# PSUM re-plan: a PSUM-resident copy of the h1 tile for the expert dot products, with the front-end stages moved onto the remaining banks

A Trainium2 kernel in raw Bass, reviewed for correctness before it was run.

## The reference

~~~python
import jax, jax.numpy as jnp
from jax import lax
import numpy as np
D_MODEL = 1024
BATCH = 1
SEQ = 1024
DEPTH = 1
N_HEADS = 8
QK_NOPE_DIM = 64
QK_ROPE_DIM = 32
QK_DIM = QK_NOPE_DIM + QK_ROPE_DIM
V_DIM = 64
Q_LORA = 256
KV_LORA = 256
ROPE_THETA = 10000.0
Q_BLOCK = 128
F_GROUPS = 4
F_GROUP_DIM = 128
F_DIM = F_GROUPS * F_GROUP_DIM
N_BRANCH = 2
IN_DIM = Q_LORA + KV_LORA + QK_ROPE_DIM + F_DIM + N_BRANCH * D_MODEL
SPLITS = (Q_LORA, Q_LORA + KV_LORA, Q_LORA + KV_LORA + QK_ROPE_DIM, Q_LORA + KV_LORA + QK_ROPE_DIM + F_DIM)
PEER_HEADS = 8
PEER_NKEYS = 128
PEER_EXPERTS = PEER_NKEYS * PEER_NKEYS
PEER_QDIM = 256
PEER_HALF = PEER_QDIM // 2
PEER_TOPK = 16
PEER_CHUNK = 128
DN_ALPHA = (2.0 * DEPTH) ** 0.25
DN_BETA = (8.0 * DEPTH) ** -0.25
LN_EPS = 1e-5
RMS_EPS = 1e-6
kernel_name = "hybrid_mla_fnet_peer_deepnorm_encoder"
def layer_norm(x, g, b):
    xf = x.astype(jnp.float32)
    mu = jnp.mean(xf, axis=-1, keepdims=True)
    var = jnp.mean(jnp.square(xf - mu), axis=-1, keepdims=True)
    y = (xf - mu) * lax.rsqrt(var + LN_EPS) * g.astype(jnp.float32) + b.astype(jnp.float32)
    return y.astype(x.dtype)
def rms_norm(x, g):
    xf = x.astype(jnp.float32)
    y = xf * lax.rsqrt(jnp.mean(jnp.square(xf), axis=-1, keepdims=True) + RMS_EPS) * g.astype(jnp.float32)
    return y.astype(x.dtype)
def rotary_tables(seq_len):
    pos = jnp.arange(seq_len, dtype=jnp.float32)
    inv = 1.0 / (ROPE_THETA ** (jnp.arange(0, QK_ROPE_DIM, 2, dtype=jnp.float32) / QK_ROPE_DIM))
    ang = pos[:, None] * inv[None, :]
    return jnp.cos(ang), jnp.sin(ang)
def apply_rope(x, cos, sin):
    xf = x.astype(jnp.float32)
    half = QK_ROPE_DIM // 2
    x1, x2 = xf[..., :half], xf[..., half:]
    return jnp.concatenate([x1 * cos - x2 * sin, x2 * cos + x1 * sin], axis=-1).astype(x.dtype)
def mla_branch(c_q, c_kv, k_rope_raw, q_norm_g, kv_norm_g, w_uq, w_uk, w_uv, w_o_attn, cos, sin):
    B, S, _ = c_q.shape
    q = (rms_norm(c_q, q_norm_g) @ w_uq).reshape(B, S, N_HEADS, QK_DIM) * (QK_DIM ** -0.5)
    q_nope = q[..., :QK_NOPE_DIM]
    q_rope = apply_rope(q[..., QK_NOPE_DIM:], cos[None, :, None, :], sin[None, :, None, :])
    c = rms_norm(c_kv, kv_norm_g)
    k_nope = (c @ w_uk).reshape(B, S, N_HEADS, QK_NOPE_DIM)
    v = (c @ w_uv).reshape(B, S, N_HEADS, V_DIM)
    k_rope = apply_rope(k_rope_raw, cos[None], sin[None])
    nb = S // Q_BLOCK
    qn_blocks = q_nope.reshape(B, nb, Q_BLOCK, N_HEADS, QK_NOPE_DIM).transpose(1, 0, 2, 3, 4)
    qr_blocks = q_rope.reshape(B, nb, Q_BLOCK, N_HEADS, QK_ROPE_DIM).transpose(1, 0, 2, 3, 4)
    def attend(blk):
        qn, qr = blk
        s = (jnp.einsum('bqhd,bkhd->bhqk', qn, k_nope, preferred_element_type=jnp.float32)
             + jnp.einsum('bqhr,bkr->bhqk', qr, k_rope, preferred_element_type=jnp.float32))
        p = jax.nn.softmax(s, axis=-1).astype(v.dtype)
        return jnp.einsum('bhqk,bkhd->bqhd', p, v)
    o = lax.map(attend, (qn_blocks, qr_blocks))
    o = o.transpose(1, 0, 2, 3, 4).reshape(B, S, N_HEADS * V_DIM)
    return o @ w_o_attn
def fourier_branch(z, w_fourier):
    B, S, _ = z.shape
    zf = z.astype(jnp.float32).reshape(B, S, F_GROUPS, F_GROUP_DIM)
    y = jnp.fft.fft2(zf, axes=(1, 3), norm='ortho').real
    return y.astype(z.dtype).reshape(B, S, F_DIM) @ w_fourier
def peer(x, w_q, keys, w_u, w_v):
    B, S, D = x.shape
    T = B * S
    xt = x.reshape(T, D)
    q = (xt @ w_q).reshape(T, PEER_HEADS, 2, PEER_HALF)
    s_half = jnp.einsum('thcd,hcnd->thcn', q, keys, preferred_element_type=jnp.float32)
    sv, si = lax.top_k(s_half, PEER_TOPK)
    cand = (sv[:, :, 0, :, None] + sv[:, :, 1, None, :]).reshape(T, PEER_HEADS, PEER_TOPK * PEER_TOPK)
    cv, ci = lax.top_k(cand, PEER_TOPK)
    ia = jnp.take_along_axis(si[:, :, 0], ci // PEER_TOPK, axis=-1)
    ib = jnp.take_along_axis(si[:, :, 1], ci % PEER_TOPK, axis=-1)
    expert = (ia * PEER_NKEYS + ib).reshape(T, PEER_HEADS * PEER_TOPK)
    gate = jax.nn.softmax(cv, axis=-1).reshape(T, PEER_HEADS * PEER_TOPK)
    nc = T // PEER_CHUNK
    hk = PEER_HEADS * PEER_TOPK
    def run(blk):
        xc, ec, gc = blk
        u = jnp.take(w_u, ec, axis=0)
        h = jnp.einsum('cd,ced->ce', xc, u, preferred_element_type=jnp.float32)
        a = (jax.nn.gelu(h, approximate=False) * gc).astype(x.dtype)
        return jnp.einsum('ce,ced->cd', a, jnp.take(w_v, ec, axis=0))
    y = lax.map(run, (xt.reshape(nc, PEER_CHUNK, D), expert.reshape(nc, PEER_CHUNK, hk), gate.reshape(nc, PEER_CHUNK, hk)))
    return y.reshape(B, S, D)
def setup_inputs(seed: int = 0) -> dict:
    key = jax.random.key(seed)
    ks = jax.random.split(key, 24)
    f32 = jnp.float32
    def nrm(k, shape, scale):
        return jax.random.normal(k, shape, f32) * scale
    L = DEPTH
    return {
        'x': nrm(ks[0], (BATCH, SEQ, D_MODEL), 1.0),
        'ln0_g': 1.0 + nrm(ks[1], (D_MODEL,), 0.02),
        'ln0_b': nrm(ks[2], (D_MODEL,), 0.02),
        'w_in': nrm(ks[3], (L, D_MODEL, IN_DIM), D_MODEL ** -0.5),
        'b_in': nrm(ks[4], (L, IN_DIM), 0.02),
        'q_norm_g': 1.0 + nrm(ks[5], (L, Q_LORA), 0.02),
        'kv_norm_g': 1.0 + nrm(ks[6], (L, KV_LORA), 0.02),
        'w_uq': nrm(ks[7], (L, Q_LORA, N_HEADS * QK_DIM), Q_LORA ** -0.5),
        'w_uk': nrm(ks[8], (L, KV_LORA, N_HEADS * QK_NOPE_DIM), KV_LORA ** -0.5),
        'w_uv': nrm(ks[9], (L, KV_LORA, N_HEADS * V_DIM), DN_BETA * KV_LORA ** -0.5),
        'w_o_attn': nrm(ks[10], (L, N_HEADS * V_DIM, D_MODEL), (N_HEADS * V_DIM) ** -0.5),
        'w_fourier': nrm(ks[11], (L, F_DIM, D_MODEL), DN_BETA * F_DIM ** -0.5),
        'w_out': nrm(ks[12], (L, D_MODEL, D_MODEL), DN_BETA * D_MODEL ** -0.5),
        'b_out': nrm(ks[13], (L, D_MODEL), 0.02),
        'ln1_g': 1.0 + nrm(ks[14], (L, D_MODEL), 0.02),
        'ln1_b': nrm(ks[15], (L, D_MODEL), 0.02),
        'peer_w_q': nrm(ks[16], (L, D_MODEL, PEER_HEADS * PEER_QDIM), D_MODEL ** -0.5),
        'peer_keys': nrm(ks[17], (L, PEER_HEADS, 2, PEER_NKEYS, PEER_HALF), PEER_HALF ** -0.5),
        'peer_w_u': nrm(ks[18], (L, PEER_EXPERTS, D_MODEL), D_MODEL ** -0.5),
        'peer_w_v': nrm(ks[19], (L, PEER_EXPERTS, D_MODEL), DN_BETA),
        'ln2_g': 1.0 + nrm(ks[20], (L, D_MODEL), 0.02),
        'ln2_b': nrm(ks[21], (L, D_MODEL), 0.02),
    }
def reference(x, ln0_g, ln0_b, w_in, b_in, q_norm_g, kv_norm_g, w_uq, w_uk, w_uv, w_o_attn, w_fourier,
              w_out, b_out, ln1_g, ln1_b, peer_w_q, peer_keys, peer_w_u, peer_w_v, ln2_g, ln2_b):
    B, S, D = x.shape
    cos, sin = rotary_tables(S)
    h = layer_norm(x, ln0_g, ln0_b)
    for l in range(DEPTH):
        p = h @ w_in[l] + b_in[l]
        c_q, c_kv, k_r, z_f, g_logits = jnp.split(p, SPLITS, axis=-1)
        y_a = mla_branch(c_q, c_kv, k_r, q_norm_g[l], kv_norm_g[l], w_uq[l], w_uk[l], w_uv[l], w_o_attn[l], cos, sin)
        y_f = fourier_branch(z_f, w_fourier[l])
        g = jax.nn.sigmoid(g_logits.astype(jnp.float32)).astype(h.dtype).reshape(B, S, N_BRANCH, D)
        m = g[:, :, 0, :] * y_a + g[:, :, 1, :] * y_f
        h = layer_norm(DN_ALPHA * h + (m @ w_out[l] + b_out[l]), ln1_g[l], ln1_b[l])
        h = layer_norm(DN_ALPHA * h + peer(h, peer_w_q[l], peer_keys[l], peer_w_u[l], peer_w_v[l]), ln2_g[l], ln2_b[l])
    return h
_drawn_inputs = setup_inputs
def setup_inputs(seed=0):
    import zlib
    import numpy as np
    out = dict(_drawn_inputs(seed))
    spreads = {}
    factors = {'b_in': 3.416, 'q_norm_g': 8.0, 'kv_norm_g': 8.0, 'ln2_g': 2.958, 'ln2_b': 2.748}
    for name, (base, spread) in spreads.items():
        noise = np.random.default_rng([zlib.crc32(name.encode()), seed]).standard_normal(out[name].shape)
        drawn = base * np.exp(spread * noise) if base else spread * noise
        out[name] = __import__('jax').numpy.asarray(drawn.astype(out[name].dtype))
    for name, factor in factors.items():
        out[name] = (out[name] * factor).astype(out[name].dtype)
    return out
~~~

## The kernel before

This version passed the check below.

Parts that the change does not touch are left out, as marked.

~~~python
import math
from contextlib import ExitStack
import concourse.bass as bass
import numpy as np
from concourse import mybir
D = 1024
S = 1024
H, NOPE, ROPE, VD = 8, 64, 32, 64
QK = NOPE + ROPE
LORA = 256
FG, FD = 4, 128
PH, NK, HALF, TOPK = 8, 128, 128, 16
P = 128
ALPHA = 2.0 ** 0.25
LN_EPS, RMS_EPS = 1e-5, 1e-6
KD = D // P
TT = S // P
TILES = 2
GROUP = TILES * P
GROUPS = S // GROUP
SLOTS = PH * TOPK
STEPS = TILES * SLOTS
BATCH = 8
AHEAD = 12
LEAD = 64
PAIRS = PH // 2
PSLOTS = SLOTS // PAIRS
NU = NV = 4
NAV = 2
NW = 4
NDFT = 4
WQ0, WM0, WO0, WP0 = 0, 4, 4 + 3 * KD, 4 + 4 * KD
CHUNKS = WP0 + 2 * PH
NEG = -3.0e38
# ... lines 35 to 41 left out
IDS = 3
# ... lines 43 to 47 left out
def layer_program(nc, x, lnp, w_lat, w_z, w_kr, b_lat, b_zT, b_krT, gqkv, w_uk, w_uv, b_gate, wstream,
                  peer_keys, peer_u, peer_v, ident_in, dft_seq, dft_ch, rope_tab, iota_in, altern_in, out):
    fp32, i32, u32 = mybir.dt.float32, mybir.dt.int32, mybir.dt.uint32
    ALU, ACT, AX = mybir.AluOpType, mybir.ActivationFunctionType, mybir.AxisListType.X
    ctx = ExitStack()
    with ctx:
        def sb(name, shape, dt=fp32):
            return ctx.enter_context(nc.sbuf_tensor(name, shape, dt))
        def sem(name):
            return ctx.enter_context(nc.semaphore(name))
        hres_d = nc.dram_tensor("hres_spill", [S, D], fp32).ap()
        hT_d = nc.dram_tensor("hT_spill", [P, KD, S], fp32).ap()
        cqT_d = nc.dram_tensor("cqT_spill", [P, 2, S], fp32).ap()
        yT_d = nc.dram_tensor("yT_spill", [P, FG, S], fp32).ap()
        KT = sb("KT", [P, H, S])
        V = sb("V", [P, TT, H * VD])
# ... lines 64 to 111 left out
        s2_flat = S2[:, :, :, :].rearrange("p t c n -> p t (c n)")
        probs, probsT = s2_flat[:, 0, 0:S], s2_flat[:, 0, S:2 * S]
        mT = s2_flat[:, 0, :].rearrange("p (c t) -> p c t", c=KD)
        qT_g = hT_g
        onehot = sb("onehot", [P, PSLOTS, TOPK])
        hT_all = rows
# ... lines 118 to 127 left out
        h_t = KT[:, 3:5, :]
        hres_t = KT[:, 5:7, :]
        blat = KT[:, 7, 0:512]
        x_t = hT_g[:, :, :].rearrange("p a b -> p (a b)").rearrange("p (t d) -> p t d", t=2)
        c_t = V[:, 0:2, :]
        cqT_all = V[:, 4:8, :].rearrange("p a b -> p (a b)").rearrange("p (c t) -> p c t", c=2)
        ckvT_all = keysT[:, :, :].rearrange("p a b -> p (a b)").rearrange("p (c t) -> p c t", c=2)
        rope_all = yo[:, 0, :]
        keys_sb = hT_g[:, :, :].rearrange("p a b -> p (a b)").rearrange("p (c d) -> p c d", c=2 * PH)
        y_part = h1_peer
        rope_tmp = prod[:, :, :].rearrange("p a b -> p (a b)")
        zsum = rope_tmp.rearrange("p (g c) -> p g c", g=FG)
        def ps(name, n):
            return ctx.enter_context(nc.psum_tensor(name, [P, n], fp32))
        acc = ps("acc", D)
        fA, fB = ps("fA", 1024), ps("fB", 1024)
        m0, m1 = ps("m0", 512), ps("m1", 512)
        banks = (fA[:, 0:512], fA[:, 512:1024], fB[:, 0:512], fB[:, 512:1024])
        cos_part, sin_part = acc[:, 0:512], acc[:, 512:1024]
        consts_in, ln0_in = sem("consts_in"), sem("ln0_in")
        x_in = [sem(f"x_in{i}") for i in range(2)]
        w_lat_in, w_z_in, w_kv_in, rope_in, keys_in, ln_in = (
            sem(n) for n in ("w_lat_in", "w_z_in", "w_kv_in", "rope_in", "keys_in", "ln_in"))
        dft_in = [sem(f"dft_in{i}") for i in range(NDFT)]
        var0, std0, h0_done, hres_made, hres_sum, h0T_ps, h0T_sb = (sem(n) for n in ("var0", "std0", "h0_done", "hres_made", "hres_sum", "h0T_ps", "h0T_sb"))
        hres_out = [sem(f"hres_out{i}") for i in range(2)]
        lat_ps, lat_ms, lat_rms, lat_done, latT_ps, latT_sb = (
            sem(n) for n in ("lat_ps", "lat_ms", "lat_rms", "lat_done", "latT_ps", "latT_sb"))
        z_ps, z_sb, kr_ps, kr_sb, kr_all = (sem(n) for n in ("z_ps", "z_sb", "kr_ps", "kr_sb", "kr_all"))
        k_ps, k_sb, v_ps, v_sb = (sem(n) for n in ("k_ps", "k_sb", "v_ps", "v_sb"))
        zc_ps, dft_used, y_mid, y_done = (sem(n) for n in ("zc_ps", "dft_used", "y_mid", "y_done"))
        z_sum = sem("z_sum")
        zc_sb = [sem(f"zc_sb{i}") for i in range(2)]
# ... lines 161 to 164 left out
        w_free = sem("w_free")
        q_ps, q_nope, q_rope, scores_ps, row_max, probs_sb, probsT_ps, probsT_sb, pv_ps = (
            sem(n) for n in ("q_ps", "q_nope", "q_rope", "scores_ps", "row_max", "probs_sb", "probsT_ps",
                             "probsT_sb", "pv_ps"))
        o_done, oT_ps, oT_sb = (sem(n) for n in ("o_done", "oT_ps", "oT_sb"))
        gates_sb, m_done = sem("gates_sb"), sem("m_done")
# ... lines 171 to 182 left out
        def tok(t):
            return slice(t * P, (t + 1) * P)
        def positive(v):
            return not isinstance(v, int) or v > 0
        def slot_of(g, i):
            return (g + 1, i - STEPS) if i >= STEPS else (g, i)
# ... lines 189 to 225 left out
        def _(pool):
            pool.wait_ge(ln0_in, 64)
            for i in range(TT):
                pool.wait_ge(h0_done, i + 1)
                if i >= 2:
                    pool.wait_ge(hres_out[i % 2], 16 * (i // 2))
                nc.gpsimd.tensor_scalar(hres_t[:, i % 2, :], h_t[:, i % 2, :], ALPHA, None, ALU.mult).then_inc(hres_made, 1)
                pool.wait_ge(hres_made, i + 1)
                nc.gpsimd.tensor_tensor(hres_t[:, i % 2, :], hres_t[:, i % 2, :], ln0[:, 2, :], ALU.add).then_inc(hres_sum, 1)
            pool.wait_ge(kr_sb, 2)
            for h in range(1, H):
# ... lines 237 to 266 left out
        def _(pe):
            mm = nc.tensor.matmul
            def tr(out_, in_):
                return nc.tensor.transpose(out_, in_, ident[:, :])
            for _ in range(NAV):
# ... lines 272 to 315 left out
            for n in range(TT * FG):
# ... lines 317 to 321 left out
                if positive(n - 3):
                    pe.wait_ge(zc_sb[n % 2], n // 2 - 1)
                mm(banks[n % 4][:, 0:2 * FD], zT[:, g, tok(tt)], dftc, start=True, stop=True).then_inc(zc_ps, 1)
            pe.wait_ge(w_kv_in, 32)
            pe.wait_ge(kr_sb, 2)
# ... lines 327 to 353 left out
            for g in range(FG):
                last = mm(m0[:, g:g + 1], zsum[:, g, :], altern[:, 0:1], start=True, stop=True)
            last.then_inc(y_mid, 1)
            pe.wait_ge(y_mid, 2)
            def chunk(g, c):
                pe.wait_ge(w_in_s[c % NW], g * (16 * CHUNKS // NW) + 16 * (c // NW + 1))
                return wring[:, c % NW, :]
            def front(g, m):
                for u in range(TILES * H):
                    a = A0 + A_PERIOD * u
                    qt, h = divmod(u, H)
                    if m == a and qt == 0:
                        c0 = WQ0 + 2 * (h // 4)
                        if h == 0:
# ... lines 368 to 379 left out
                        for k in range(2):
                            last = mm(m0[:, 0:GROUP], wring[:, (c0 + k) % NW, o:o + P], cqT_g[:, k, :],
                                      start=k == 0, stop=k == 1)
                        last.then_inc(q_ps, 1)
                        if h % 4 == 3:
                            pe.drain().then_inc(w_free, 1)
                            pe.drain().then_inc(w_free, 1)
                    if m == a + 2:
                        if qt == 0:
                            pe.wait_ge(q_nope, g * H + h + 1)
                            pe.wait_ge(q_rope, g * H + h + 1)
                        if positive(g * TILES * H + u):
                            pe.wait_ge(probs_sb, g * TILES * H + u)
                        if u == 0:
                            if positive(g * TILES):
                                pe.wait_ge(h1T_sb, g * TILES)
                        for half in range(2):
                            last = mm(fA[:, half * 512:(half + 1) * 512], qT_g[0:QK, h, tok(qt)],
                                      KT[0:QK, h, half * 512:(half + 1) * 512], start=True, stop=True)
                        last.then_inc(scores_ps, 1)
                    if m == a + 5:
                        pe.wait_ge(probs_sb, g * TILES * H + u + 1)
                        if positive(g * TILES * H + u):
                            pe.wait_ge(probsT_sb, g * TILES * H + u)
                        for k in range(TT):
                            last = tr(fB[:, tok(k)], probs[:, tok(k)])
                        last.then_inc(probsT_ps, 1)
                    if m == a + 7:
                        pe.wait_ge(probsT_sb, g * TILES * H + u + 1)
                        if h == 0:
                            if positive(g * TILES + qt):
                                pe.wait_ge(o_done, g * TILES + qt)
                        for k in range(TT):
                            last = mm(m1[:, h * VD:(h + 1) * VD], probsT[:, tok(k)], V[:, k, h * VD:(h + 1) * VD],
                                      start=k == 0, stop=k == TT - 1)
                        last.then_inc(pv_ps, 1)
                    if h == H - 1 and m == a + 9:
                        pe.wait_ge(o_done, g * TILES + qt + 1)
                        if positive(g * TILES + qt):
                            pe.wait_ge(oT_sb, g * TILES + qt)
                        for c in range(4):
                            last = tr(m0[:, tok(c)], o_sb[:, tok(c)])
                        last.then_inc(oT_ps, 1)
                for dc in range(KD):
                    a = M0 + M_PERIOD * dc
                    gb, yb = banks[dc % 2], banks[2 + dc % 2]
                    for j in range(2):
                        if m == a + 2 * j:
                            if dc == 0 and j == 0:
                                pe.wait_ge(hT_in, 16 + 16 * (g + 1))
                                pe.wait_ge(probsT_sb, (g + 1) * TILES * H)
                            if j == 0:
                                if positive(g * KD + dc - 1):
                                    pe.wait_ge(gates_sb, g * KD + dc - 1)
                            w = chunk(g, WM0 + 3 * dc + j)
                            for k in range(KD):
                                last = mm(gb[:, j * GROUP:(j + 1) * GROUP], w[:, tok(k)], hT_g[:, k, :],
                                          start=k == 0, stop=k == KD - 1)
                            last.then_inc(w_free, 1)
                    if m == a + 4:
                        if dc == 0:
                            pe.wait_ge(yT_in, 16 * (g + 1))
                            pe.wait_ge(oT_sb, (g + 1) * TILES)
                        if positive(g * KD + dc - 1):
                            pe.wait_ge(m_done, g * KD + dc - 1)
                        w = chunk(g, WM0 + 3 * dc + 2)
                        for j, src in ((0, oT), (1, yT_g)):
                            for k in range(4):
                                last = mm(yb[:, j * GROUP:(j + 1) * GROUP], w[:, tok(4 * j + k)], src[:, k, :],
                                          start=k == 0, stop=k == 3)
                        last.then_inc(w_free, 1)
                for k in range(KD):
                    if m == O0 + 2 * k:
                        if k == 0:
                            pe.wait_ge(m_done, (g + 1) * KD)
                        w = chunk(g, WO0 + k)
                        for t in range(TILES):
                            for half in range(2):
                                last = mm(banks[2 * t + half], mT[:, k, tok(t)], w[:, half * 512:(half + 1) * 512],
                                          start=k == 0, stop=k == KD - 1)
                        last.then_inc(w_free, 1)
                for t in range(TILES):
                    if m == L0 + 4 + 4 * t:
                        pe.wait_ge(h1_done, g * TILES + t + 1)
                        for k in range(KD):
                            last = tr((fA, fB)[t][:, tok(k)], h1_front[:, t, tok(k)])
                        last.then_inc(h1T_ps, 1)
                for qc in range(2 * PH):
                    a = K0 + K_PERIOD * qc
                    if m == a:
                        if qc == 0:
                            pe.wait_ge(h1T_sb, (g + 1) * TILES)
                            pe.wait_ge(oT_sb, (g + 1) * TILES)
                        if positive(g * 2 * PH + qc - 1):
                            pe.wait_ge(qc_sb, g * 2 * PH + qc - 1)
                        w = chunk(g, WP0 + qc)
                        for k in range(KD):
                            last = mm(m0[:, (qc % 2) * GROUP:(qc % 2 + 1) * GROUP], w[:, tok(k)], hT_g[:, k, :],
                                      start=k == 0, stop=k == KD - 1)
                        last.then_inc(w_free, 1)
                    if m == a + 3:
# ... lines 481 to 483 left out
                        for t in range(TILES):
                            last = mm(m1[:, (qc % 2) * GROUP + t * P:(qc % 2) * GROUP + (t + 1) * P],
                                      qcT[:, qc % 2, tok(t)], keysT[:, qc, :], start=True, stop=True)
                        last.then_inc(s_ps, 1)
            def dft(m):
                if m % 2 == 1 and m < 2 * TT * FG:
                    n = m // 2
                    g, tt = divmod(n, TT)
                    if tt == 0 and g > 0:
                        pe.wait_ge(y_done, g)
                    pe.wait_ge(dft_in[n % NDFT], 16 * (n // NDFT + 1))
                    for cs, part in enumerate((cos_part, sin_part)):
                        last = mm(part, zcs[:, tt, g, cs * FD:(cs + 1) * FD], dft_ring[:, n % NDFT, cs, :],
                                  start=tt == 0, stop=tt == TT - 1)
                    last.then_inc(dft_used, 1)
            def peer(g, i):
                g, i = slot_of(g, i)
                if i % SLOTS == 0:
                    pe.wait_ge(acc_free, g * TILES + i // SLOTS + 1)
                pe.wait_ge(scaled, NV + g * STEPS + i + 1)
                for k in range(KD):
                    last = mm(acc[:, tok(k)], av[:, i % NAV, tok(k)], ident[:, :], is_transpose=True,
                              start=i % SLOTS == 0 and k % 4 == 0, stop=i % SLOTS == SLOTS - 1, skip_group_check=True)
                last.then_inc(av_free, 1)
# ... lines 508 to 531 left out
        def _(dve):
            v = nc.vector
            def stats(n, src, var_ready):
# ... lines 535 to 538 left out
                dve.drain()
                v.tensor_scalar(sd[:, n, 0:1], mv[:, n, 1:2], LN_EPS, None, ALU.add).then_inc(var_ready, 1)
            def normalise(n, dst, src, std_ready, count, gamma, beta, done):
                v.scalar_tensor_tensor(out=dst, in0=src, scalar=mv[:, n, 0:1], in1=gamma, op0=ALU.subtract, op1=ALU.mult)
# ... lines 543 to 552 left out
            def latents(i):
# ... lines 554 to 556 left out
                c = c_t[:, i % 2, :]
                v.tensor_tensor(c, m0[:, :], blat, ALU.add).then_inc(lat_ms, 1)
                dve.drain()
                for j in range(2):
# ... lines 561 to 563 left out
                dve.drain()
                v.tensor_scalar(rq[:, 0:2], rq[:, 0:2], 1.0 / LORA, RMS_EPS, ALU.mult, ALU.add).then_inc(lat_rms, 1)
                dve.wait_ge(lat_rms, 2 * i + 2)
                v.reciprocal(rq[:, 0:2], rq[:, 2:4])
                dve.drain()
                v.tensor_scalar(c[:, 0:LORA], c[:, 0:LORA], rq[:, 0:1], None, ALU.mult)
                v.tensor_scalar(c[:, LORA:], c[:, LORA:], rq[:, 1:2], None, ALU.mult).then_inc(lat_done, 1)
            def stats0(i):
                dve.wait_ge(x_in[i % 2], 16 * (i // 2 + 1))
# ... lines 573 to 590 left out
            for half in range(2):
                cols = slice(half * 512, (half + 1) * 512)
                dve.wait_ge(kr_ps, half + 1)
                bank = (m0, m1)[half]
                v.scalar_tensor_tensor(out=rope_tmp[64:96, 0:512], in0=bank[64:96, :], scalar=bkr[64:96, 0:1],
# ... lines 596 to 599 left out
                v.tensor_tensor(KT[64:96, 0, cols], rope_tmp[64:96, 0:512], ybuf[64:96, 0:512],
                                ALU.add).then_inc(kr_sb, 1)
                dve.drain()
            for n in range(0, TT * FG, 2):
                tt, g = divmod(n, FG)
                dve.wait_ge(zc_ps, n + 1)
                v.tensor_copy(zcs[:, tt, g, :], banks[n % 4][:, 0:2 * FD]).then_inc(zc_sb[0], 1)
            dve.wait_ge(zc_sb[0], TT * FG // 2)
            dve.wait_ge(zc_sb[1], TT * FG // 2)
            v.reduce_sum(zsum, zcs[:, :, :, 0:FD].rearrange("p t g c -> p g c t"), AX).then_inc(z_sum, 1)
            dve.wait_ge(stored, 16)
            for i in range(TT):
                dve.wait_ge(v_ps, i + 1)
                v.tensor_copy(V[:, i, :], (m0, m1)[i % 2][:, :]).then_inc(v_sb, 1)
            for b in range(4):
                dve.wait_ge(keys_ps, b + 1)
                v.tensor_copy(keysT[:, 4 * b:4 * b + 4, :].rearrange("p a b -> p (a b)"),
                              (m0, m1)[b % 2][:, :]).then_inc(keys_sbuf, 1)
            dve.wait_ge(y_mid, 1)
            v.tensor_copy(ymid[:, :], m0[:, 0:FG]).then_inc(y_mid, 1)
            dve.drain()
            def topk(vals, val16, idx16):
# ... lines 622 to 630 left out
            def front(g, m):
                for u in range(TILES * H):
                    a = A0 + A_PERIOD * u
                    qt, h = divmod(u, H)
                    if m == a and qt == 0:
                        dve.wait_ge(q_ps, g * H + h + 1)
                        if h == 0:
                            dve.wait_ge(q_in, 32 * g + 32)
                        v.tensor_tensor(prod[64:96, 0, :], m0[64:96, 0:GROUP], rope_g[64:96, :], ALU.mult)
                        v.tensor_tensor(prod[64:96, 1, :], m0[96:128, 0:GROUP], rope_g[96:128, :], ALU.mult)
                        dve.drain()
                        v.tensor_tensor(qT_g[64:96, h, :], prod[64:96, 0, :], prod[64:96, 1, :],
                                        ALU.add).then_inc(q_rope, 1)
                        dve.drain()
                    if m == a + 2:
                        dve.wait_ge(scores_ps, g * TILES * H + u + 1)
                        v.reduce_max(nmax[:, u % 2:u % 2 + 1], fA[:, :], AX)
                        dve.drain()
                        v.tensor_scalar(nmax[:, u % 2:u % 2 + 1], nmax[:, u % 2:u % 2 + 1], -(QK ** -0.5), None,
                                        ALU.mult).then_inc(row_max, 1)
                    if m == a + 5:
                        dve.wait_ge(probsT_ps, g * TILES * H + u + 1)
                        if positive(g * TILES * H + u):
                            dve.wait_ge(pv_ps, g * TILES * H + u)
                        v.tensor_copy(probsT, fB[:, :]).then_inc(probsT_sb, 1)
                    if h == H - 1 and m == a + 8:
                        dve.wait_ge(pv_ps, g * TILES * H + u + 1)
                        if positive(g * TILES + qt):
                            dve.wait_ge(oT_ps, g * TILES + qt)
                        v.reciprocal(rrow[:, qt, :], rowsum[:, qt, :])
                        dve.drain()
                        v.tensor_tensor(o_sb[:, :].rearrange("p (h d) -> p h d", h=H),
                                        m1[:, :].rearrange("p (h d) -> p h d", h=H),
                                        rrow[:, qt, :].unsqueeze(2).to_broadcast([P, H, VD]),
                                        ALU.mult).then_inc(o_done, 1)
                for dc in range(KD):
                    if m == M0 + M_PERIOD * dc + 5:
                        dve.wait_ge(gates_sb, g * KD + dc + 1)
                        dve.wait_ge(w_free, used(g, WM0 + 3 * dc + 2))
                        v.tensor_tensor(prod[:, :, :].rearrange("p a b -> p (a b)"),
                                        sg[:, :, :].rearrange("p a b -> p (a b)"), banks[2 + dc % 2], ALU.mult)
                        dve.drain()
                        v.tensor_tensor(mT[:, dc, :], prod[:, 0, :], prod[:, 1, :], ALU.add).then_inc(m_done, 1)
                        dve.drain()
                for t in range(TILES):
                    if m == L0 + 4 * t:
                        if t == 0:
                            dve.wait_ge(w_free, used(g, WP0 - 1))
                            dve.wait_ge(hres_in, 16 * (g + 1))
                        v.tensor_tensor(h1_front[:, t, :], h1_front[:, t, :], (fA, fB)[t][:, :], ALU.add)
                        dve.drain()
                        stats(1, h1_front[:, t, :], var1)
                    if m == L0 + 4 * t + 2:
                        normalise(1, h1_front[:, t, :], h1_front[:, t, :], std1, g * TILES + t + 1,
                                  ln[:, 0, :], ln[:, 1, :], h1_done)
                retrieve(g, 0, m, T0, T_PERIOD)
            def retrieve(g, t, m, t0, period):
                for h in range(PH):
                    a = t0 + period * h
                    for c in range(2):
                        if m == a + c:
                            if c == 0:
                                dve.wait_ge(s_sb, g * 2 * PH + 2 * h + 2)
                                dve.nop(nofuse=True)
                            topk(S2[:, t, 2 * h + c, :], sv[:, t, 2 * h + c, :], si[:, t, 2 * h + c, :])
                    if m == a + 2:
                        dve.drain()
                        cand = S2[:, t, 2 * h:2 * h + 2, :].rearrange("p a b -> p (a b)")
                        v.tensor_tensor(cand.rearrange("p (i j) -> p i j", i=TOPK),
                                        sv[:, t, 2 * h, :].unsqueeze(2).to_broadcast([P, TOPK, TOPK]),
                                        sv[:, t, 2 * h + 1, :].unsqueeze(1).to_broadcast([P, TOPK, TOPK]), ALU.add)
                        dve.drain()
                        topk(cand, cv[:, t, h, :], ci[:, t, h, :])
                for q in range(PAIRS):
# ... lines 705 to 718 left out
                    for c in range(2):
                        if m == a + 1 + c:
# ... lines 721 to 724 left out
                            for h in range(2):
                                oh = onehot[:, h * TOPK:(h + 1) * TOPK, :]
                                number = sv[:, t, 2 * (2 * q + h) + c, :]
                                v.tensor_tensor(oh, oh, number.unsqueeze(1).to_broadcast([P, TOPK, TOPK]), ALU.mult)
                            dve.drain()
                            v.reduce_sum(cab[:, c, :], onehot[:, :, :], AX)
                    if m == a + 3:
                        dve.drain()
                        v.scalar_tensor_tensor(out=ids_peer[:, t, part], in0=cab[:, 0, :], scalar=float(NK),
                                               in1=cab[:, 1, :], op0=ALU.mult, op1=ALU.add).then_inc(handed, 1)
                        if q == 0:
                            v.tensor_copy(h1_peer[:, t, :], h1_front[:, t, :]).then_inc(h1_handed, 1)
                        dve.wait_ge(gexp_done, (g * TILES + t) * PAIRS + q + 1)
                        v.reduce_sum(gsum[:, :], gates, AX)
                        dve.drain()
                        v.reciprocal(gsum[:, :], gsum[:, :])
                        dve.drain()
                        v.tensor_tensor(gate_peer[:, t, part].rearrange("p (h k) -> p h k", h=2), gates,
                                        gsum[:, :].unsqueeze(2).to_broadcast([P, 2, TOPK]), ALU.mult)
                        dve.drain()
            def dot(g, i):
                g, i = slot_of(g, i)
                t = i // SLOTS
                dve.wait_ge(u_in[i % NU], g * (16 * STEPS // NU) + 16 * (i // NU + 1))
                row = u_rows[:, i % NU, :]
                b = i // BATCH % 2
                v.tensor_tensor_reduce(out=row, in0=row, in1=h1_peer[:, t, :], scale=1.0, scalar=0.0, op0=ALU.mult,
                                       op1=ALU.add, accum_out=dots[:, b, i % BATCH:i % BATCH + 1]).then_inc(u_free, 1)
            def coefs(g, k):
                g, i = slot_of(g, k * BATCH)
                k = i // BATCH
                dve.wait_ge(act_done, g * (STEPS // BATCH) + k + 1)
                if positive(g * STEPS + BATCH * (k - 1)):
                    dve.wait_ge(scaled, NV + g * STEPS + BATCH * (k - 1))
                t, s0 = divmod(k * BATCH, SLOTS)
                v.tensor_tensor(coef[:, k % 2, :], act_out[:, k % 2, :], gate_peer[:, t, s0:s0 + BATCH],
                                ALU.mult).then_inc(coef_done, 1)
            def finish(g, t):
                dve.wait_ge(y_ps, g * TILES + t + 1)
                v.scalar_tensor_tensor(out=ybuf[:, :], in0=h1_peer[:, t, :], scalar=ALPHA, in1=acc[:, :],
                                       op0=ALU.mult, op1=ALU.add).then_inc(acc_free, 1)
                dve.drain()
                stats(2, ybuf, var2)
# ... lines 768 to 770 left out
            def peer(g, m, last):
                if has_slot(g, m + LEAD + AHEAD, last):
                    dot(g, m + LEAD + AHEAD)
                if m % BATCH == 5 and has_slot(g, m + LEAD + BATCH, last):
                    coefs(g, (m + LEAD) // BATCH + 1)
            def dft(m):
                if m % (2 * TT) == 2 * TT - 1 and m < 2 * TT * FG:
                    g = m // (2 * TT)
                    dve.wait_ge(dft_used, TT * (g + 1))
# ... lines 780 to 784 left out
                    dve.drain()
                    v.tensor_tensor(y[:, 0:512], cos_part, ybuf[:, 0:512], ALU.add)
                    v.tensor_tensor(y[:, S - 1:S // 2:-1], cos_part[:, 1:512], ybuf[:, 1:512],
                                    ALU.subtract).then_inc(y_done, 1)
# ... lines 789 to 810 left out
        def _(act):
# ... lines 812 to 815 left out
            def load_queries(g):
                act.dma_start(cqT_g[:, :, :], cqT_d[:, :, bass.ds(g * GROUP, GROUP)]).then_inc(q_in, 16)
                act.dma_start(rope_g[64:128, :], rope_tab[:, bass.ds(g * GROUP, GROUP)]).then_inc(q_in, 16)
            def latent_cols(i):
                act.wait_ge(latT_ps, i + 1)
# ... lines 821 to 854 left out
            for n in range(1, TT * FG, 2):
                tt, g = divmod(n, FG)
                act.wait_ge(zc_ps, n + 1)
                s.activation(zcs[:, tt, g, :], banks[n % 4][:, 0:2 * FD], ACT.Copy).then_inc(zc_sb[1], 1)
            act.wait_ge(kr_sb, 2)
            for n in range(H):
# ... lines 861 to 874 left out
            def front(g, m):
                if m == 0 and positive(g):
                    act.wait_ge(handed, (g * TILES - 1) * PAIRS)
                    load_queries(g)
                for u in range(TILES * H):
                    a = A0 + A_PERIOD * u
                    qt, h = divmod(u, H)
                    if m == a and qt == 0:
                        act.wait_ge(q_ps, g * H + h + 1)
                        s.activation(qT_g[0:NOPE, h, :], m0[0:NOPE, 0:GROUP], ACT.Copy).then_inc(q_nope, 1)
                    if m == a + 3:
                        act.wait_ge(row_max, g * TILES * H + u + 1)
                        if positive(g * TILES * H + u):
                            act.wait_ge(probsT_ps, g * TILES * H + u)
                        s.activation(probs, fA[:, :], ACT.Exp, bias=nmax[:, u % 2:u % 2 + 1], scale=QK ** -0.5,
                                     accum_out=rowsum[:, qt, h:h + 1]).then_inc(probs_sb, 1)
                    if h == H - 1 and m == a + 10:
                        act.wait_ge(oT_ps, g * TILES + qt + 1)
                        s.activation(oT[:, :, tok(qt)], m0[:, :].rearrange("p (c t) -> p c t", c=4),
                                     ACT.Copy).then_inc(oT_sb, 1)
                if m == A0 + A_PERIOD * (TILES * H - 1) + 3:
                    act.wait_ge(scores_ps, (g + 1) * TILES * H)
                    act.dma_start(hT_g[:, :, :], hT_d[:, :, bass.ds(g * GROUP, GROUP)]).then_inc(hT_in, 16)
                if m == M0 - 3:
                    act.dma_start(yT_g, yT_d[:, :, bass.ds(g * GROUP, GROUP)]).then_inc(yT_in, 16)
                for dc in range(KD):
                    if m == M0 + M_PERIOD * dc + 3:
                        act.wait_ge(w_free, used(g, WM0 + 3 * dc + 1))
                        if positive(g * KD + dc):
                            act.wait_ge(m_done, g * KD + dc)
                        for j in range(2):
                            last = s.activation(sg[:, j, :], banks[dc % 2][:, j * GROUP:(j + 1) * GROUP], ACT.Sigmoid,
                                                bias=bg[:, j, dc:dc + 1])
                        last.then_inc(gates_sb, 1)
                if m == HAND1 + 2:
                    if positive(2 * g):
                        act.wait_ge(h1_handed, 2 * g)
                    act.dma_start(h1_front, hres_d[bass.ds(g * GROUP, GROUP), :].rearrange("(t p) d -> p t d", p=P)
                                  ).then_inc(hres_in, 16)
                for t in range(TILES):
                    if m == L0 + 4 * t + 1:
                        act.wait_ge(var1, g * TILES + t + 1)
                        s.activation(sd[:, 1, 1:2], sd[:, 1, 0:1], ACT.Sqrt).then_inc(std1, 1)
                    if m == L0 + 4 * t + 6:
                        act.wait_ge(h1T_ps, g * TILES + t + 1)
                        s.activation(hT_g[:, :, tok(t)], (fA, fB)[t][:, :].rearrange("p (k t) -> p k t", k=KD),
                                     ACT.Copy).then_inc(h1T_sb, 1)
                for qc in range(2 * PH):
                    a = K0 + K_PERIOD * qc
                    if m == a + 1:
                        act.wait_ge(w_free, used(g, WP0 + qc))
                        if positive(g * 2 * PH + qc - 1):
                            act.wait_ge(s_ps, g * 2 * PH + qc - 1)
                        s.activation(qcT[:, qc % 2, :], m0[:, (qc % 2) * GROUP:(qc % 2 + 1) * GROUP],
                                     ACT.Copy).then_inc(qc_sb, 1)
                    if m == a + 4:
                        act.wait_ge(s_ps, g * 2 * PH + qc + 1)
                        s.activation(S2[:, :, qc, :],
                                     m1[:, (qc % 2) * GROUP:(qc % 2 + 1) * GROUP].rearrange("p (t n) -> p t n", t=TILES),
                                     ACT.Copy).then_inc(s_sb, 1)
                gate_exp(g, 0, m, T0, T_PERIOD)
# ... lines 936 to 941 left out
            def gelu(g, k):
# ... lines 943 to 945 left out
                s.activation(act_out[:, k % 2, :], dots[:, k % 2, :], ACT.Gelu).then_inc(act_done, 1)
            def scale(g, i):
                g, i = slot_of(g, i)
                if i % BATCH == 0:
# ... lines 950 to 953 left out
                s.activation(av[:, i % NAV, :], v_rows[:, i % NV, :], ACT.Copy,
                             scale=coef[:, b, i % BATCH:i % BATCH + 1]).then_inc(scaled, 1)
            def evict(g, t):
                act.wait_ge(stored, 16 * (g * TILES + t) + 16)
                act.wait_ge(av_free, NAV + g * STEPS + (t + 1) * SLOTS)
                s.activation(ybuf[:, :], acc[:, :], ACT.Copy).then_inc(yT_sb, 1)
            def finish(g, t):
                act.wait_ge(var2, g * TILES + t + 1)
                s.activation(sd[:, 2, 1:2], sd[:, 2, 0:1], ACT.Sqrt).then_inc(std2, 1)
            def store(g, t):
                act.wait_ge(out_ready, g * TILES + t + 1)
                act.dma_start(out[bass.ds(g * GROUP + t * P, P), :], ybuf[:, :]).then_inc(stored, 16)
            def dft(m):
                n = m // 2 - 1 + NDFT
# ... lines 968 to 1009 left out
def kernel(**inputs):
# ... lines 1011 to 1049 left out
    arrays = {
# ... lines 1051 to 1071 left out
        "iota_in": np.tile(np.arange(TOPK, dtype=np.float32), (P, 1)),
# ... lines 1073 to 1076 left out
    for name, a in arrays.items():
        a = np.ascontiguousarray(a)
        feeds[f"in_{name}"] = a
        args.append(nc.dram_tensor(f"in_{name}", a.shape, mybir.dt.from_np(a.dtype), kind="ExternalInput").ap())
    args.append(nc.dram_tensor("out_h", (S, D), mybir.dt.float32, kind="ExternalOutput").ap())
# ... lines 1082 to 1085 left out
~~~

## The change

The expert dot products read both operands from SBUF, so the Vector engine takes the read interface it shares with GpSimd. The change keeps the current h1 tile in two PSUM banks, `h1_ps`, and refills it once per 128-slot tile, so each dot has a single SBUF input. To free those banks, the front end of later groups transposes the probabilities back into `fA`. The gating, output-projection and h1-transpose stages use `fA` plus the pair `m0`/`m1`, now allocated together as `mB`. Group 0 still transposes into the `h1_ps` banks, because no dots are running yet.

~~~diff
--- before.py
+++ after.py
@@ -139,11 +139,14 @@
         zsum = rope_tmp.rearrange("p (g c) -> p g c", g=FG)
         def ps(name, n):
             return ctx.enter_context(nc.psum_tensor(name, [P, n], fp32))
         acc = ps("acc", D)
-        fA, fB = ps("fA", 1024), ps("fB", 1024)
-        m0, m1 = ps("m0", 512), ps("m1", 512)
-        banks = (fA[:, 0:512], fA[:, 512:1024], fB[:, 0:512], fB[:, 512:1024])
+        fA, h1_ps, mB = ps("fA", 1024), ps("h1_ps", D), ps("mB", 1024)
+        m0, m1 = mB[:, 0:512], mB[:, 512:1024]
+        banks = (fA[:, 0:512], fA[:, 512:1024], h1_ps[:, 0:512], h1_ps[:, 512:1024])
+        fbanks = (fA[:, 0:512], fA[:, 512:1024], m0, m1)
+        def turned(g):
+            return h1_ps if isinstance(g, int) and g == 0 else fA
         cos_part, sin_part = acc[:, 0:512], acc[:, 512:1024]
         consts_in, ln0_in = sem("consts_in"), sem("ln0_in")
         x_in = [sem(f"x_in{i}") for i in range(2)]
         w_lat_in, w_z_in, w_kv_in, rope_in, keys_in, ln_in = (
@@ -392,8 +395,10 @@
                             pe.wait_ge(probs_sb, g * TILES * H + u)
                         if u == 0:
                             if positive(g * TILES):
                                 pe.wait_ge(h1T_sb, g * TILES)
+                        if u > 0 and turned(g) is fA:
+                            pe.wait_ge(probsT_sb, g * TILES * H + u)
                         for half in range(2):
                             last = mm(fA[:, half * 512:(half + 1) * 512], qT_g[0:QK, h, tok(qt)],
                                       KT[0:QK, h, half * 512:(half + 1) * 512], start=True, stop=True)
                         last.then_inc(scores_ps, 1)
@@ -401,9 +406,9 @@
                         pe.wait_ge(probs_sb, g * TILES * H + u + 1)
                         if positive(g * TILES * H + u):
                             pe.wait_ge(probsT_sb, g * TILES * H + u)
                         for k in range(TT):
-                            last = tr(fB[:, tok(k)], probs[:, tok(k)])
+                            last = tr(turned(g)[:, tok(k)], probs[:, tok(k)])
                         last.then_inc(probsT_ps, 1)
                     if m == a + 7:
                         pe.wait_ge(probsT_sb, g * TILES * H + u + 1)
                         if h == 0:
@@ -421,9 +426,9 @@
                             last = tr(m0[:, tok(c)], o_sb[:, tok(c)])
                         last.then_inc(oT_ps, 1)
                 for dc in range(KD):
                     a = M0 + M_PERIOD * dc
-                    gb, yb = banks[dc % 2], banks[2 + dc % 2]
+                    gb, yb = fbanks[dc % 2], fbanks[2 + dc % 2]
                     for j in range(2):
                         if m == a + 2 * j:
                             if dc == 0 and j == 0:
                                 pe.wait_ge(hT_in, 16 + 16 * (g + 1))
@@ -454,16 +459,16 @@
                             pe.wait_ge(m_done, (g + 1) * KD)
                         w = chunk(g, WO0 + k)
                         for t in range(TILES):
                             for half in range(2):
-                                last = mm(banks[2 * t + half], mT[:, k, tok(t)], w[:, half * 512:(half + 1) * 512],
+                                last = mm(fbanks[2 * t + half], mT[:, k, tok(t)], w[:, half * 512:(half + 1) * 512],
                                           start=k == 0, stop=k == KD - 1)
                         last.then_inc(w_free, 1)
                 for t in range(TILES):
                     if m == L0 + 4 + 4 * t:
                         pe.wait_ge(h1_done, g * TILES + t + 1)
                         for k in range(KD):
-                            last = tr((fA, fB)[t][:, tok(k)], h1_front[:, t, tok(k)])
+                            last = tr((fA, mB)[t][:, tok(k)], h1_front[:, t, tok(k)])
                         last.then_inc(h1T_ps, 1)
                 for qc in range(2 * PH):
                     a = K0 + K_PERIOD * qc
                     if m == a:
@@ -651,9 +656,9 @@
                     if m == a + 5:
                         dve.wait_ge(probsT_ps, g * TILES * H + u + 1)
                         if positive(g * TILES * H + u):
                             dve.wait_ge(pv_ps, g * TILES * H + u)
-                        v.tensor_copy(probsT, fB[:, :]).then_inc(probsT_sb, 1)
+                        v.tensor_copy(probsT, turned(g)[:, :]).then_inc(probsT_sb, 1)
                     if h == H - 1 and m == a + 8:
                         dve.wait_ge(pv_ps, g * TILES * H + u + 1)
                         if positive(g * TILES + qt):
                             dve.wait_ge(oT_ps, g * TILES + qt)
@@ -667,18 +672,18 @@
                     if m == M0 + M_PERIOD * dc + 5:
                         dve.wait_ge(gates_sb, g * KD + dc + 1)
                         dve.wait_ge(w_free, used(g, WM0 + 3 * dc + 2))
                         v.tensor_tensor(prod[:, :, :].rearrange("p a b -> p (a b)"),
-                                        sg[:, :, :].rearrange("p a b -> p (a b)"), banks[2 + dc % 2], ALU.mult)
+                                        sg[:, :, :].rearrange("p a b -> p (a b)"), fbanks[2 + dc % 2], ALU.mult)
                         dve.drain()
                         v.tensor_tensor(mT[:, dc, :], prod[:, 0, :], prod[:, 1, :], ALU.add).then_inc(m_done, 1)
                         dve.drain()
                 for t in range(TILES):
                     if m == L0 + 4 * t:
                         if t == 0:
                             dve.wait_ge(w_free, used(g, WP0 - 1))
                             dve.wait_ge(hres_in, 16 * (g + 1))
-                        v.tensor_tensor(h1_front[:, t, :], h1_front[:, t, :], (fA, fB)[t][:, :], ALU.add)
+                        v.tensor_tensor(h1_front[:, t, :], h1_front[:, t, :], (fA, mB)[t][:, :], ALU.add)
                         dve.drain()
                         stats(1, h1_front[:, t, :], var1)
                     if m == L0 + 4 * t + 2:
                         normalise(1, h1_front[:, t, :], h1_front[:, t, :], std1, g * TILES + t + 1,
@@ -745,11 +750,15 @@
             def dot(g, i):
                 g, i = slot_of(g, i)
                 t = i // SLOTS
                 dve.wait_ge(u_in[i % NU], g * (16 * STEPS // NU) + 16 * (i // NU + 1))
+                if i % SLOTS == 0:
+                    dve.drain()
+                    v.tensor_copy(h1_ps[:, :], h1_peer[:, t, :])
+                    dve.drain()
                 row = u_rows[:, i % NU, :]
                 b = i // BATCH % 2
-                v.tensor_tensor_reduce(out=row, in0=row, in1=h1_peer[:, t, :], scale=1.0, scalar=0.0, op0=ALU.mult,
+                v.tensor_tensor_reduce(out=row, in0=row, in1=h1_ps[:, :], scale=1.0, scalar=0.0, op0=ALU.mult,
                                        op1=ALU.add, accum_out=dots[:, b, i % BATCH:i % BATCH + 1]).then_inc(u_free, 1)
             def coefs(g, k):
                 g, i = slot_of(g, k * BATCH)
                 k = i // BATCH
@@ -902,9 +911,9 @@
                         act.wait_ge(w_free, used(g, WM0 + 3 * dc + 1))
                         if positive(g * KD + dc):
                             act.wait_ge(m_done, g * KD + dc)
                         for j in range(2):
-                            last = s.activation(sg[:, j, :], banks[dc % 2][:, j * GROUP:(j + 1) * GROUP], ACT.Sigmoid,
+                            last = s.activation(sg[:, j, :], fbanks[dc % 2][:, j * GROUP:(j + 1) * GROUP], ACT.Sigmoid,
                                                 bias=bg[:, j, dc:dc + 1])
                         last.then_inc(gates_sb, 1)
                 if m == HAND1 + 2:
                     if positive(2 * g):
@@ -916,9 +925,9 @@
                         act.wait_ge(var1, g * TILES + t + 1)
                         s.activation(sd[:, 1, 1:2], sd[:, 1, 0:1], ACT.Sqrt).then_inc(std1, 1)
                     if m == L0 + 4 * t + 6:
                         act.wait_ge(h1T_ps, g * TILES + t + 1)
-                        s.activation(hT_g[:, :, tok(t)], (fA, fB)[t][:, :].rearrange("p (k t) -> p k t", k=KD),
+                        s.activation(hT_g[:, :, tok(t)], (fA, mB)[t][:, :].rearrange("p (k t) -> p k t", k=KD),
                                      ACT.Copy).then_inc(h1T_sb, 1)
                 for qc in range(2 * PH):
                     a = K0 + K_PERIOD * qc
                     if m == a + 1:
~~~

## The check

The check is the build for the chip, then a run in the instruction-level simulator with its race detector on. The run must end, and the outputs must be finite and agree with the reference within bounds. The ways it can end:

A. it passes
B. a data race: two accesses to the same memory (SBUF, PSUM or DRAM) that nothing orders, a PSUM bank conflict among them
C. a semaphore race: a wait that different increments can meet, or an increment or clear that is not ordered with a wait and can change what the wait sees
D. deadlock or hang: instructions wait on each other for ever, whether the build finds the cycle, the simulator stops, or the run times out
E. NaN or inf turns up in an output or on the way
F. wrong values: finite, but they differ from the reference by more than the check allows
G. a read of memory that was never written or still holds another tile's data, or an access out of bounds
H. the build refuses the kernel: no space, an operand or instruction that the hardware rules do not allow, or a check of the builder such as low-precision accumulation
I. the chip stops the program with an error

## The review, before the run

**Space and shapes.** `acc`, `fA`, `h1_ps` and `mB` take two banks each, eight in all. `m0` and `m1` are bank-aligned halves of `mB`, so every matmul output stays inside one bank. They are now APs instead of tensors, but only indexed and rearranged, as `cos_part` and `h_t` already are.

**`fA` in the attention stage, g ≥ 1 (riskiest).** One pair of banks now carries this chain:
- PE writes scores; DVE runs `reduce_max`; ACT runs exp.
- PE transposes into `fA` after `pe.wait_ge(probs_sb, g * TILES * H + u + 1)`. Exp waited for `row_max`, so both readers are finished.
- DVE copies to `probsT` after `probsT_ps`.
- Scores u overwrite after the new `pe.wait_ge(probsT_sb, g * TILES * H + u)`. The count is right: u copies of this group are done, the last being copy u−1.
- For u = 0, `pe.wait_ge(h1T_sb, g * TILES)` covers the previous group's last use of `fA`.
- The gate matmuls wait for `probsT_sb` at (g+1)·16.

Group 0 keeps separate banks and its old waits.

**Deadlock from that wait.** Scores u+1 sit at a+A_PERIOD+2 and transposes u at a+5. With A_PERIOD ≥ 3, PE issues the transposes first; at exactly 3 they share a step, but the `for u` loop visits u first. DVE likewise places copy u before `reduce_max` u+1. With a period of 5 or more, the PV wait at a+7 already covers the new one. A period of 2 would hang. The constant is not shown, but the stages plausibly fit in the roughly 180 steps before the next group's dots with a period near 4. With 4, PE at step c+1 waits for DVE at step c, so peer work of step c on PE is already issued.

**`m0`/`m1` in the gating stage.**
- dc = 0 writes `m0` after `oT_sb` reaches (g+1)·2, so ACT has read the last oT.
- dc = 1 writes `m1`. Its reader, the `o_sb` multiply, finished before `o_done`, which precedes oT.
- dc ≥ 2 waits for `m_done` at g·8+dc−1, so product dc−2 is complete.
- ACT reads `fbanks[dc % 2]` and DVE reads `fbanks[2 + dc % 2]`, matching PE's `gb` and `yb`.

**Output projection and LN1.** The four `fbanks` are rewritten after `m_done` reaches (g+1)·8. DVE adds from `(fA, mB)[t]` after `w_free`. PE transposes into the same pair after `h1_done`, and ACT reads after `h1T_ps`. The key stage takes `m0` only after `h1T_sb` reaches (g+1)·2, and `m1` later, so tile 1's h1T in `mB` is safe. The key stage is still the last user of `m0` and `m1`, so the hand-over to the next group is unchanged.

**`h1_ps`.** After group 0's attention only DVE touches it. PE's last write is ordered by `probsT_ps` before the DVE copy. Dots run in slot order, so one buffer suffices: tile 0 fills at slot 0 and tile 1 at slot 128. `slot_of` maps slot 256 to slot 0 of g+1. `h1_peer` is filled by `retrieve` earlier in the DVE stream, as the old dot already required. A drain before the copy covers the write-after-read and one after it covers the read-after-write. All 1024 columns are written.

**Operand rules.** The dot has one PSUM and one SBUF tensor input, which the Trainium skill's "PSUM — Partial Sum Buffer" page permits. The PSUM write is fp32. The same page says DVE writes leave the accumulate bits alone, and no later matmul accumulates into `h1_ps`.

**Numerics.** Values stay fp32; only the operand's location changes.

**Leftover names.** No visible use of `fB` remains. A hidden startup use would stop the build.

**Least trusted place:** the new `probsT_sb` wait ahead of the scores, because its safety rests on the step schedule.

Chances: A 0.80, B 0.05, C 0.01, D 0.07, E 0.005, F 0.02, G 0.01, H 0.03, I 0.005.

Forecast: A

## The result

The version passed the check.

## An earlier try

An earlier version of this change failed with a data race:

~~~text
RaceCondition: Single-core race (core 0)
WRITE(h1_ps) without proper synchronization with prior op READ(h1_ps) which is DVE instruction #1408, but this WRITE is only synchronized with DVE instructions through #1403.
Prior Instruction I-16427 : DVE TENSOR_TENSOR_REDUCE wait:S[u_landed3]>=R[DVE_tmp_16418] out=[dt.float32@rows_set+3072:[[8192, 128], [1, 1024]], dt.float32@dots_set+15:[[16, 128], [1, 1]]] in=[dt.float32@rows_set+3072:[[8192, 128], [1, 1024]], dt.float32@h1_ps_set:[[1024, 128], [1, 1024]], 0, 1] isa_opcode=174 verify=True op_name=TENSOR_TENSOR_REDUCE rd1_en=True subdim=0 shape=CustomDveShape.TTSS imm2=0.0 row=1 perf_max=0 stateful=False 
Current Instruction I-16433 : DVE TensorCopy wait:S[u_landed0]>=R[DVE_tmp_16430] out=[dt.float32@h1_ps_set:[[1024, 128], [1, 1024]]] in=[dt.float32@hh_set+2048:[[4096, 128], [1, 1024]]] 
~~~

From that version to this one:

~~~diff
--- before.py
+++ after.py
@@ -746,18 +746,19 @@
                         dve.drain()
                         v.tensor_tensor(gate_peer[:, t, part].rearrange("p (h k) -> p h k", h=2), gates,
                                         gsum[:, :].unsqueeze(2).to_broadcast([P, 2, TOPK]), ALU.mult)
                         dve.drain()
             def dot(g, i):
                 g, i = slot_of(g, i)
                 t = i // SLOTS
                 dve.wait_ge(u_in[i % NU], g * (16 * STEPS // NU) + 16 * (i // NU + 1))
                 if i % SLOTS == 0:
+                    dve.drain()
                     v.tensor_copy(h1_ps[:, :], h1_peer[:, t, :])
                     dve.drain()
                 row = u_rows[:, i % NU, :]
                 b = i // BATCH % 2
                 v.tensor_tensor_reduce(out=row, in0=row, in1=h1_ps[:, :], scale=1.0, scalar=0.0, op0=ALU.mult,
                                        op1=ALU.add, accum_out=dots[:, b, i % BATCH:i % BATCH + 1]).then_inc(u_free, 1)
             def coefs(g, k):
                 g, i = slot_of(g, k * BATCH)
                 k = i // BATCH
~~~

## Why

**The refill of `h1_ps` is the place the earlier try decides.** Every dot reads `in1=h1_ps[:, :]`, and at `i % SLOTS == 0` the Vector engine writes `v.tensor_copy(h1_ps[:, :], h1_peer[:, t, :])`. Reader and writer are the same engine, and one buffer serves all tiles.

The earlier try had the drain after the copy but none before it. Its race report names a `TENSOR_TENSOR_REDUCE` that reads `h1_ps` and a later `TensorCopy` that writes it. The reported output `dots_set+15` is half 1, column 7, so i is 15 modulo 16. That fits the last dot of a tile, directly before the refill. Which of the two tiles it was depends on where `h1_peer` starts, a line left out.

The copy was "only synchronized with DVE instructions through #1403", while the read was #1408. The preceding `dve.wait_ge(u_in[i % NU], ...)` waits for a row to land. If the gather's issuer waits on `u_free` before reusing a row, this covers the dot four slots back, not the three since. That part is inferred, as the issuing lines are left out.

The only difference to the passing version is the added `dve.drain()` before the copy. It orders all earlier dots before the write. The drain after the copy orders the write before the first dot; a version without that one was not run.

**No other engine touches `h1_ps` while dots run, as far as the printed lines show.** PE writes it at startup through `banks` and in group 0 through `turned(g)`. The last transposes signal `probsT_ps`, and the Vector engine waits for that before its `probsT` copy. From group 1 on, `turned(g)` returns `fA`, and the gate, projection and h1 stages use `fbanks` and `(fA, mB)`. Leaving one of those on `banks[2]` or `banks[3]` would have let PE overwrite h1 under the dots (not run).

**`fA` now holds scores and then transposed probabilities.** Transposes wait for `probs_sb` at u+1, so exp and, through `row_max`, the maximum have read the scores. The next scores wait for `pe.wait_ge(probsT_sb, g * TILES * H + u)`, which means copies 0 to u−1 of this group are done. At u = 0 the `h1T_sb` wait covers the previous group. Without the new wait, a step period below 5 would let PE issue scores u before the PV wait of u−1, with the copy perhaps still reading (not run).

The new wait needs transposes u−1 earlier in PE's code than scores u. Counted from `A0`, they stand at steps `A_PERIOD * (u - 1) + 5` and `A_PERIOD * u + 2`. A period of 3 or more gives that order, with the `for u` loop breaking the tie at 3. The run ended, so the left-out constant is not 2.

**`mB` inherits waits that were there for other data.**
- `pe.wait_ge(oT_sb, (g + 1) * TILES)` protected `oT`. It now also keeps PE off `m0` until ACT has read it. It covers `m1` through `o_done`, which precedes the oT transposes.
- `pe.wait_ge(h1T_sb, (g + 1) * TILES)` before the key stage now also protects ACT's read of `mB`.

**Values.** `h1_ps` is fp32 and the copy covers all 1024 columns. The dot has one PSUM and one SBUF input. `finish` still takes `h1_peer` from SBUF beside `acc`. Moving that operand to `h1_ps` would have given two PSUM inputs, and the Trainium skill's "PSUM — Partial Sum Buffer" page says the second then reads as zeros.

**Not settled.** No run removes the `probsT_sb` wait or the second drain, so their need rests on reading. Whether the change saves time is not shown.

## On a chip

No run on a chip is shown. There the reused banks `fA` and `mB` depend on the semaphores in the code; the Trainium skill's "PSUM — Partial Sum Buffer" page says a same-bank, same-quadrant collision raises an error and can return wrong data, and that a drain waits for the engine to go fully idle. Whether the write-after-read of the earlier try would have corrupted data on a chip rests on nothing shown.

## The review in hindsight

The forecast was right. The deciding step was "A drain before the copy covers the write-after-read and one after it covers the read-after-write", the first half of which is the point where the earlier try failed. The counts for the `probsT_sb` wait, the `oT_sb` and `h1T_sb` guards on `mB`, and the single PSUM input all hold against the printed code.

One weakness is the weighting. The review put its least trust in the `probsT_sb` wait and gave the ordering of the refill against the dots one sentence, without saying why `u_in` alone would not order the copy behind the last dots. The period "near 4" was a guess, but the case analysis of 2, 3 and 5 or more did not depend on it.

## What to carry to other kernels

When a read-only operand is moved into a single buffer that is refilled, check both directions on the engine that owns it: the last reads before the refill and the first read after it. Order in one engine's instruction stream did not satisfy the race detector here; an explicit drain before the write did. When stages are moved to other banks, list each old wait that now also guards a bank and confirm that its count covers the last reader there.
